# A change to a kernel

A Trainium2 kernel in raw Bass. Each change is traced through the code before it is run; then its result is given, and at the end why.

## The inputs

From the reference program:

~~~python
D_MODEL = 1024
BATCH = 1
SEQ = 256
DEPTH = 2
HEAD_DIM = 64
ROPE_DIM = HEAD_DIM // 4
ROPE_THETA = 500000.0
NORM_EPS = 1e-6
NEG_INF = -1e30
FORCE_SCORE = 1e6
NSA_HEADS = 8
NSA_KV_GROUPS = 2
NSA_HPG = NSA_HEADS // NSA_KV_GROUPS
CMP_LEN = 32
CMP_STRIDE = 16
SLC_BLOCK = 64
SLC_TOPK = 16
WINDOW = 512
FOX_HEADS = 8
Q_BLOCK = 128
SLC_SUB = 32
NSA_Q = NSA_HEADS * HEAD_DIM
NSA_KV = NSA_KV_GROUPS * HEAD_DIM
NSA_GATES = 3 * NSA_HEADS
FOX_W = FOX_HEADS * HEAD_DIM
A_SPLITS = (NSA_Q, NSA_KV, NSA_KV, NSA_KV, NSA_KV, NSA_KV, NSA_KV, NSA_GATES, FOX_W, FOX_W, FOX_W, FOX_HEADS)
IN_A_WIDTH = sum(A_SPLITS)
MIX_A_WIDTH = NSA_Q + FOX_W
GLA_HEADS = 4
GLA_DK = D_MODEL // 2
GLA_DV = D_MODEL
GLA_DK_HEAD = GLA_DK // GLA_HEADS
GLA_DV_HEAD = GLA_DV // GLA_HEADS
GLA_RANK = 16
GLA_TAU = 16.0
GLA_CHUNK = 64
C_SPLITS = (GLA_DK, GLA_DK, GLA_DV, GLA_DV, GLA_RANK)
IN_C_WIDTH = sum(C_SPLITS)
D_FF = ((8 * D_MODEL // 3 + 127) // 128) * 128
N_EXPERTS = 8
TOP_K = 2
~~~

The reference program's inputs, by name, type and shape:

~~~text
x: float32 [1, 256, 1024]
a_norm: float32 [1, 1024]
a_w_in: float32 [1, 1024, 2848]
a_q_norm: float32 [1, 64]
a_k_norm: float32 [1, 64]
a_pe_k: float32 [1, 32, 64]
a_pe_v: float32 [1, 32, 64]
a_cmp_k_w1: float32 [1, 2048, 64]
a_cmp_k_w2: float32 [1, 64, 64]
a_cmp_v_w1: float32 [1, 2048, 64]
a_cmp_v_w2: float32 [1, 64, 64]
a_gate_bias: float32 [1, 24]
a_fox_q_norm: float32 [1, 64]
a_fox_k_norm: float32 [1, 64]
a_fox_f_bias: float32 [1, 8]
a_w_out: float32 [1, 1024, 1024]
f_norm: float32 [1, 1024]
f_w_gate: float32 [1, 1024, 2816]
f_w_up: float32 [1, 1024, 2816]
f_w_down: float32 [1, 2816, 1024]
c_norm: float32 [1, 1024]
c_w_in: float32 [1, 1024, 3088]
c_w_a2: float32 [1, 16, 512]
c_b_a: float32 [1, 512]
c_o_norm: float32 [1, 256]
c_w_out: float32 [1, 1024, 1024]
m_norm: float32 [1, 1024]
m_router: float32 [1, 1024, 8]
m_w_gate: float32 [1, 8, 1024, 2816]
m_w_up: float32 [1, 8, 1024, 2816]
m_w_down: float32 [1, 8, 2816, 1024]
~~~

## The kernel

This version passes the check below. Parts that the changes do not touch are left out, as marked.

~~~python
from contextlib import ExitStack
import concourse.bass as bass
import numpy as np
from concourse import mybir
F32 = mybir.dt.float32
F32R = mybir.dt.float32r
BF16 = mybir.dt.bfloat16
I32 = mybir.dt.int32
U32 = mybir.dt.uint32
ALU = mybir.AluOpType
ACT = mybir.ActivationFunctionType
AX = mybir.AxisListType
P = 128
SEQ, DM = 256, 1024
NT = SEQ // P
NK = DM // P
# ... lines 17 to 24 left out
NCH = DFF // CH
BLK = 512
UB = 4
RAW = 6
# ... lines 29 to 35 stand in the diff
RING = 3
A_IN_CG, C_IN_CG = 6, 6
U_A_IN = 0
U_A_OUT = U_A_IN + A_IN_CG * NK // UB
U_FFN = U_A_OUT + 2 * NK // UB
CHUNK_UNITS = (NK + 4) // UB
U_C_IN = U_FFN + NCH * CHUNK_UNITS
U_C_OUT = U_C_IN + C_IN_CG * NK // UB
U_MOE = U_C_OUT + 2 * NK // UB
EXP_UNITS = NCH * CHUNK_UNITS
# ... lines 46 to 50 left out
C_ID, C_TRI, C_ONES, C_IOTA, C_LEV = 0, 128, 256, 384, 512
C_ROPE = C_LEV + 64 * (NLEV - 1)
C_CROPE = C_ROPE + NT * 32
C_CBIAS = C_CROPE + 32
C_CMASK = C_CBIAS + NT * 16
# ... lines 56 to 62 stand in the diff
R_ROUTER = R_BA + GH
R_A1 = R_ROUTER + NK * NE
R_PE = R_A1 + NK * 16
R_END = R_PE + 2 * 16
def constants():
# ... lines 68 to 87 left out
    for t in range(NT):
        seen = (ends[None, :] <= (t * P + i)[:, None])
        c[:, C_CBIAS + 16 * t:C_CBIAS + 16 * t + NCMP] = np.where(seen, 0.0, NEG)
# ... lines 91 to 96 stand in the diff
    return c
def masks():
    i = np.arange(P)
    m = np.zeros((P, 1024 + P), np.float32)
    late = np.where(i[:, None] >= i[None, :], 0.0, NEG)
    for h in range(4):
        m[:, h * P:(h + 1) * P] = late
    m[:, 512 + 128:512 + 256] = late
# ... lines 105 to 111 stand in the diff
            return ctx.enter_context(nc.sbuf_tensor(name, shape, dt))
        def sem(name):
            return ctx.enter_context(nc.semaphore(name))
        raw = sb("raw", [P, RAW, UB, BLK])
# ... lines 116 to 118 left out
        hn = sb("hn", [P, NT, DM])
        hT_hi = sb("hT_hi", [P, NK, SEQ], F32R)
        hT_lo = sb("hT_lo", [P, NK, SEQ], F32R)
        sw = sb("sw", [P, 384], F32R)
        cst = sb("cst", [P, C_END])
# ... lines 124 to 128 left out
        rstd = sb("rstd", [P, NT])
# ... lines 130 to 150 left out
        ident = cst[:, C_ID:C_ID + P]
        tri = cst[:, C_TRI:C_TRI + P]
        ones = cst[:, C_ONES:C_ONES + P]
        iota = cst[:, C_IOTA:C_IOTA + P]
        mident = msk[:, 1024:1024 + P]
        bank = [ctx.enter_context(nc.psum_tensor(f"bank{i}", [P, 512], F32)) for i in range(8)]
# ... lines 157 to 192 left out
        sums = c0(6 * 8).rearrange("p (s h) -> p s h", s=6)
# ... lines 194 to 227 left out
        hn_hi = sb("hn_hi", [P, NT, DM], F32R)
        hn_lo = sb("hn_lo", [P, NT, DM], F32R)
        y_hi = sb("y_hi", [P, DM], F32R)
        y_lo = sb("y_lo", [P, DM], F32R)
# ... lines 232 to 241 stand in the diff
        mx = cf(16).rearrange("p (t n) -> p t n", t=2)
        idf = cf(16).rearrange("p (t n) -> p t n", t=2)
        ee = cf(2)
        w12 = cf(4).rearrange("p (t n) -> p t n", t=2)
        oh = cf(2 * 16).rearrange("p (w t n) -> p w t n", w=2, t=2)
        gate = cf(24).rearrange("p (t n) -> p t n", t=2)
        slot = cf(24).rearrange("p (t n) -> p t n", t=2)
        picked = cf(16).rearrange("p (t n) -> p t n", t=2)
        cur = cf(4).rearrange("p (w t) -> p w t", w=2)
        over = cf(2 * NE).rearrange("p (w n) -> p w n", w=2)
# ... lines 252 to 257 stand in the diff
            hn_lo hn_hi y_hi xg_tmp xg_hi h2_hi m_h2_hi proj kc_psum kc blk hid hid_in tanh gelu cmp2
            cmp2_sb kcmp_ss kcmp_rstd kcmp kcmpT_psum kcmpT vrep vbd head_ss head_rstd head_done gate_z
            gate_e fox_z fox_l fox_lf cum aug headT_psum headT foxT_psum foxT cmp_s cmp_d cmp_e cmp_p
# ... lines 261 to 267 stand in the diff
            return sum(NT * NK if j in GAINED else NT * 2 for j in range(g))
        def gain_col(g, k):
            return R_ON + k % 2 if g == 4 else R_NORM + NK * GAINED[g] + k
# ... lines 271 to 284 left out
        X_MOE = 12
        def dense_g(c, half):
            return half if c == 0 else 3 * c - 1 + half
        def dense_d(c):
            return 4 + 3 * c if c < NCH - 1 else EXP_UNITS - 1
        def pos_g(c, half, fresh):
# ... lines 291 to 298 stand in the diff
            return (e - NE) * (16 * per_round) + 16 * (loads_before(sl, U_END) + pos // RAW + 1)
        block = ctx.enter_context(nc.Block())
        @block.sync
        def _(sp):
            def fetch(u):
                hole = sum(u >= at for at in HOLES)
                sp.dma_start(raw[:, u % RAW, :, :], w_d[u + hole, :, :].rearrange("p (b n) -> p b n", b=UB))\
                  .then_inc(s_loaded[u % RAW], 16)
            sp.dma_start(x[:, 0, :], x_d[0:P, :]).then_inc(S["x_in"], 16)
            sp.dma_start(cst[:, C_ID:C_ID + P], const_d[:, C_ID:C_ID + P]).then_inc(S["ident_in"], 16)
            sp.dma_start(sml[:, :], small_d[:, :]).then_inc(S["gain_in"], 16)
            fetch(0)
            sp.dma_start(x[:, 1, :], x_d[P:2 * P, :]).then_inc(S["x_in1"], 16)
            fetch(1)
            sp.dma_start(cst[:, C_ID + P:C_END], const_d[:, C_ID + P:C_END]).then_inc(S["const_in"], 16)
            fetch(2)
            for dst, src in ((arena[:, scr0:scr0 + 2176], comp_d[:, :]), (msk_bits[:, :], mask_d[:, :]),
                             (wa2[:, :], wa2_d[:, :])):
                sp.dma_start(dst, src).then_inc(S["late_in"], 16)
            for u in range(3, RAW):
                fetch(u)
            def stream(first, last, hole):
                with sp.Fori(first, last) as it:
                    for s_ in range(RAW):
                        sp.wait_ge(S["w_lo"], (it - 1) * RAW + s_ + 1)
                        sp.dma_start(raw[:, s_, :, :], w_d[bass.ds(it * RAW + (s_ + hole), 1), :, :]
                                     .rearrange("a p (b n) -> p (a b) n", b=UB)).then_inc(s_loaded[s_], 16)
            def single(u):
                sp.wait_ge(S["w_lo"], u - RAW + 1)
# ... lines 328 to 335 left out
            sp.wait_ge(S["route"], 1)
            n_over = sp.value_load(ovi[0:1, 0:1], min_val=0, max_val=OVER_ROUNDS)
            with sp.Fori(0, OVER_ROUNDS) as r:
                with sp.If(n_over > r):
                    who = sp.value_load(ovi[0:1, bass.ds(r + 1, 1)], min_val=0, max_val=NE - 1)
                    for i, at in enumerate(EXP_ORDER):
                        sp.wait_ge(S["w_lo"], r * EXP_UNITS + (U_END + max(0, i - RAW + 1)))
                        sl = (U_END + i) % RAW
                        sp.dma_start(raw[:, sl, :, :],
# ... lines 345 to 351 stand in the diff
        def _(pool):
            chain = [0]
            def link(ins):
                chain[0] += 1
                ins.then_inc(S["pool_chain"], 1)
                pool.wait_ge(S["pool_chain"], chain[0])
# ... lines 358 to 372 left out
            norm(1)
            norm(2)
            for t in range(NT):
# ... lines 376 to 381 stand in the diff
            def mm3(out_, a_hi, a_lo, b_hi, b_lo, start, stop):
                mm(out_, a_hi, b_hi, start=start, stop=False)
                mm(out_, a_hi, b_lo, start=False, stop=False)
# ... lines 385 to 409 left out
            def group(u0, cg, banks, width=BLK):
                for k in range(NK):
# ... lines 412 to 419 left out
                    if b % UB == UB - 1:
                        last.then_inc(S["units_used"], 1)
# ... lines 422 to 710 left out
            def group_with(u0, cg, banks, middle):
                for k in range(NK):
# ... lines 713 to 721 left out
                    if b % UB == UB - 1:
                        last.then_inc(S["units_used"], 1)
# ... lines 724 to 747 left out
            by_tile(U_C_OUT, 1, C_OUT_BANKS[1], None, (1, 2),
                    lambda: transposes(x, 5, 0, lambda half: pe.wait_ge(S["x_ready"], 8 + 1 + 2 * half)))
            transposes(x, 5, 1, lambda half: pe.wait_ge(S["x_ready"], 8 + 2 + 2 * half))
            keep_busy(3, 5)
            small_products(5, sw_router, bank[4][0:16, 0:SEQ]).then_inc(S["logitsT_psum"], 1)
# ... lines 753 to 759 left out
            pe.wait_ge(S["picked"], 1)
            mm(bank[1][:, 0:8], tri, picked[:, 0, :], start=True, stop=True)
            mm(bank[1][:, 8:16], ones, picked[:, 0, :], start=True, stop=False)
# ... lines 763 to 794 stand in the diff
                    pe.wait_ge(S["w_lo"], e * EXP_UNITS + (U_MOE + pos + 1))
                    sl = (base + pos) % SPLIT
                    return lambda b: (whi[:, sl, b, :], wlo[:, sl, b, :])
                def m_gate_up(c, half):
                    w = split_unit(pos_g(c, half, fresh))
                    tokens = slice(par * P, (par + 1) * P)
# ... lines 801 to 803 left out
                    last.then_inc(S["units_used"], 1)
                def m_hidden_T(c):
                    pe.wait_ge(S["m_hact"], e * NCH + (c + 1))
                    if c or not fresh:
                        pe.wait_ge(S["m_h2T"], e * NCH + c)
                    for j in range(2):
                        last = nc.tensor.transpose(bank[2][:, j * P:(j + 1) * P],
                                                   hact[:, (par + c) % 2, j * P:(j + 1) * P], ident)
                    last.then_inc(S["m_h2T_psum"], 1)
                def m_down(c):
# ... lines 814 to 820 stand in the diff
                            last = mm3(bank[4 + half][:, :], h2_hi[:, (par + c) % 2, j * P:(j + 1) * P],
                                       h2_lo[:, (par + c) % 2, j * P:(j + 1) * P], *w(2 * j + half),
# ... lines 823 to 831 stand in the diff
                        pe.wait_ge(S["m_hact"], e * NCH + (c - 1))
                    m_gate_up(c, 0)
# ... lines 834 to 873 stand in the diff
                    expert(e, U_END, 0, fresh=True, drain=True, second=True)
        @block.scalar
        def _(act):
            A = nc.scalar.activation
            def norm(n, t):
                if n == 0:
                    act.wait_ge(S[("x_in", "x_in1")[t]], 16)
                elif n == 2:
                    act.wait_ge(S["x_ready"], 4 + 2 * (t + 1))
                else:
                    act.wait_ge(S["x_ready"], (0, 0, 0, 8)[n] + 3 + t)
                A(hn[:, t, :], x[:, t, :], ACT.Square, accum_out=ss[:, t:t + 1]).then_inc(S["ss"], 1)
            def split(u):
                act.wait_ge(s_loaded[u % RAW], 16 * (u // RAW + 1))
                if u >= SPLIT:
                    act.wait_ge(S["units_used"], u - SPLIT + 1)
                nc.scalar.copy(whi[:, u % SPLIT, :, :], raw[:, u % RAW, :, :]).then_inc(S["w_hi"], 1)
            def turned(g, t):
                cols = slice(t * P, (t + 1) * P)
                for half in range(2):
                    src = bank[TURN_BANKS[g][t][half]]
                    act.wait_ge(S["hT_psum"], 4 * g + 2 * t + half + 1)
                    if g not in GAINED:
                        nc.scalar.copy(hT_hi[:, half * 4:half * 4 + 4, cols],
                                       src[:, :].rearrange("p (k n) -> p k n", k=4)).then_inc(S["hT_hi"], 1)
                        continue
                    for j in range(4):
                        k = half * 4 + j
                        gc = gain_col(g, k)
                        A(hT_hi[:, k, cols], src[:, j * P:(j + 1) * P], ACT.Copy, scale=sml[:, gc:gc + 1])\
                          .then_inc(S["hT_hi"], 1)
# ... lines 905 to 913 left out
            for parts, src in small_weights:
                nc.scalar.copy(parts[:, :, 0, :], src).then_inc(S["sw_hi"], 1)
            act.wait_ge(S["rstd"], 1)
# ... lines 917 to 1062 left out
            nc.scalar.copy(far, bank[LEVEL_BANKS[NLEV]][:, :]).then_inc(S["far_sb"], 1)
# ... lines 1064 to 1079 left out
            act.wait_ge(S["rstd"], 4)
            for t in range(NT):
                A(hn_hi[:, t, :], x[:, t, :], ACT.Copy, scale=rstd[:, t:t + 1]).then_inc(S["hn_hi"], 1)
# ... lines 1083 to 1096 stand in the diff
                    A(y_hi[:, half * BLK:(half + 1) * BLK], bank[4 + half][:, :], ACT.Copy, scale=gslot[:, 0:1])\
                      .then_inc(S["y_hi"], 1)
            def expert(e, base, par, loads, fresh=False, drain=False, second=False):
                def split_unit(pos):
                    if pos >= EXP_UNITS and drain:
                        return
                    u = base + pos
                    act.wait_ge(s_loaded[u % RAW], loads(pos))
                    act.wait_ge(S["units_used"],
                                e * EXP_UNITS + (U_MOE + (max(pos - SPLIT + 1, 0) if second else pos - SPLIT + 1)))
                    nc.scalar.copy(whi[:, u % SPLIT, :, :], raw[:, u % RAW, :, :]).then_inc(S["w_hi"], 1)
                def hidden_turned(c):
# ... lines 1109 to 1151 stand in the diff
                with act.If(n_over > e - NE):
                    expert(e, U_END, 0, lambda pos: loads_over(e, pos), fresh=True, drain=True, second=True)
        @block.vector
        def _(dve):
            V = nc.vector
            chain = [0]
            def link(ins):
                chain[0] += 1
                ins.then_inc(S["dve_chain"], 1)
                dve.wait_ge(S["dve_chain"], chain[0])
            def bc(ap, axis, n):
                a = ap.unsqueeze(axis)
                shape = list(a.shape)
                shape[axis] = n
                return a.to_broadcast(shape)
            def split(u):
                dve.wait_ge(S["w_hi"], u + 1)
                V.tensor_tensor(wlo[:, u % SPLIT, :, :], raw[:, u % RAW, :, :], whi[:, u % SPLIT, :, :].bitcast(F32),
                                ALU.subtract).then_inc(S["w_lo"], 1)
            def turned(g, t):
                cols = slice(t * P, (t + 1) * P)
                for half in range(2):
                    src = bank[TURN_BANKS[g][t][half]]
                    if g not in GAINED:
                        at = (slice(None), slice(half * 4, half * 4 + 4), cols)
                        dve.wait_ge(S["hT_hi"], turned_at(g, t, half * 4))
                        V.tensor_tensor(hT_lo[at], src[:, :].rearrange("p (k n) -> p k n", k=4),
                                        hT_hi[at].bitcast(F32), ALU.subtract).then_inc(S["hT"], 1)
                        continue
                    dve.wait_ge(S["hT_hi"], turned_at(g, t, half * 4 + 3))
# ... lines 1182 to 1187 left out
            def residual(u0, cg, t, banks, tiles):
                if t == 0:
                    dve.wait_ge(S["tile0"], tiles)
                else:
                    dve.wait_ge(S["units_used"], u0 + 2 * (cg + 1))
                xs = x[:, t, cg * BLK:(cg + 1) * BLK]
                V.tensor_tensor(xs, xs, bank[banks[cg][t]][:, :], ALU.add).then_inc(S["x_ready"], 1)
# ... lines 1195 to 1214 left out
            def four(buf, nh):
                return buf[:, 0:NT * nh * 16].rearrange("p (t h d) -> p t h d", t=NT, h=nh)
# ... lines 1217 to 1233 left out
            for v in range(2):
                for g in range(NG):
                    first = kc2[:, v, g, :].rearrange("p (m j w) -> p j m w", j=8, w=2)[:, :, :, 0]
# ... lines 1237 to 1414 left out
            for t in range(NT):
                dve.wait_ge(S["first_rows"] if t == 0 else S["units_used"], 1 if t == 0 else U_C_IN)
                for half in range(2):
                    xs = x[:, t, half * BLK:(half + 1) * BLK]
                    V.tensor_tensor(xs, xs, bank[4 + 2 * t + half][:, :], ALU.add).then_inc(S["x_ready"], 1)
# ... lines 1420 to 1542 left out
            V.tensor_copy(hact[0:16, 0, :], bank[4][0:16, 0:SEQ]).then_inc(S["logitsT"], 1)
# ... lines 1544 to 1552 left out
            V.tensor_tensor(ee, mx[:, :, 1], mx[:, :, 0], ALU.subtract).then_inc(S["gap"], 1)
# ... lines 1554 to 1557 left out
            V.tensor_tensor(picked, oh[:, 0, :, :], oh[:, 1, :, :], ALU.add).then_inc(S["picked"], 1)
            def gates():
# ... lines 1560 to 1574 left out
            def overflow():
# ... lines 1576 to 1580 left out
                for col in (slot, gate):
                    link(V.tensor_tensor(ovt, bc(col[:, :, 0:NE], 2, R), bc(osel, 1, NT), ALU.mult))
                    link(V.tensor_reduce(col[:, :, NE:NE + R], ovt, AX.X, ALU.add))
                link(V.tensor_scalar(slot[:, :, NE:NE + R], slot[:, :, NE:NE + R], -float(CAP), None, ALU.add))
# ... lines 1585 to 1621 stand in the diff
                        return
                    u = base + pos
                    dve.wait_ge(S["w_hi"], e * EXP_UNITS + (U_MOE + pos + 1))
                    V.tensor_tensor(wlo[:, u % SPLIT, :, :], raw[:, u % RAW, :, :],
                                    whi[:, u % SPLIT, :, :].bitcast(F32), ALU.subtract).then_inc(S["w_lo"], 1)
                def hidden_lower(c):
                    dve.wait_ge(S["m_h2_hi"], e * NCH + (c + 1))
# ... lines 1629 to 1643 stand in the diff
                                    bank[(par + c) % 2][:, CH:2 * CH], ALU.mult).then_inc(S["m_hact"], 1)
# ... lines 1645 to 1677 stand in the diff
                with dve.If(n_over > e - NE):
                    expert(e, U_END, 0, fresh=True, drain=True, second=True)
def pack_blocks(w):
    rows, cols = w.shape
# ... lines 1682 to 1691 left out
    return np.concatenate([np.concatenate([g, u], axis=3), d], axis=1)
# ... lines 1693 to 1697 left out
    return np.array([o[0] for o in order]), np.array([o[1] for o in order])
def layout(inp):
# ... lines 1700 to 1703 left out
    first = pack_blocks(np.concatenate([kc, vc, ksl, kwn], axis=1))
# ... lines 1705 to 1714 left out
    for e in range(NE):
        blocks = pack_ffn(a(inp["m_w_gate"])[0, e], a(inp["m_w_up"])[0, e], a(inp["m_w_down"])[0, e])
        units = blocks.reshape(NCH, CHUNK_UNITS, UB, P, BLK).transpose(0, 1, 3, 2, 4).reshape(NCH, CHUNK_UNITS, P, -1)
        at = U_MOE + e * EXP_UNITS
        for i, first in enumerate((at, at + 1, at + 8)):
            stream[first:first + EXP_UNITS:CHUNK_UNITS] = units[:, i]
    small = np.zeros((P, R_END), np.float32)
    for at, name in ((R_QN, "a_q_norm"), (R_KN, "a_k_norm"), (R_FQ, "a_fox_q_norm"), (R_FK, "a_fox_k_norm"),
                     (R_GB, "a_gate_bias"), (R_FB, "a_fox_f_bias")):
# ... lines 1724 to 1731 left out
    for v, name in enumerate(("a_pe_k", "a_pe_v")):
        small[:, R_PE + 16 * v:R_PE + 16 * (v + 1)] = a(inp[name])[0].reshape(16, P).T
    comp = np.zeros((P, 2176), np.float32)
    for v, c in enumerate("kv"):
# ... lines 1736 to 1749 stand in the diff
    import concourse.bacc as bacc
    from concourse.bass_utils import run_bass_kernel_spmd
    nc = bacc.Bacc("TRN2", target_bir_lowering=False, num_devices=1)
    arrays = {k: np.ascontiguousarray(v) for k, v in layout(inputs).items()}
# ... lines 1754 to 1759 stand in the diff
~~~

## The check

Each version is built for the chip and then run in the instruction-level simulator with its race detector on. The run must end, and the outputs must be finite and agree with the reference within bounds. A version can fail by a data race, a semaphore race, a deadlock, NaN or inf, wrong values, a read of memory that it has not written, or a refusal by the build. The simulator fills memory that was never written with NaN and refuses most reads of bytes that still belong to an earlier tile. The race detector takes semaphore waits and drains, with what follows from them, as order. Queue order serves between TensorE's matmuls and transposes, except in the row-tile case below; on another engine it does not order a compute instruction's write after an earlier compute instruction's read, whatever the distance. It also counts as data races, when nothing orders them, two engines on one PSUM bank and 32-partition quadrant, reads included; two matmuls from different row tiles of one tiling mode into one bank and quadrant; and two Pool instructions in which different Q7 cores both read or both write the same 16 partitions, the cores being counted from each operand's start partition. A wait on an engine's compute instruction covers its earlier compute instructions. Most reads of SBUF or PSUM bytes last written under another tensor's name are refused, padding included.

## Change 1, to the kernel above

~~~diff
--- before.py
+++ after.py
@@ -29,7 +29,9 @@
 SPLIT = 3
 NE = 8
 CAP = 128
-SCATTER, TURN, GATHER = 2, 4, 6
+TURN, GATHER = 4, 6
+Y_NONE = (NE - 1) * CAP
+TABLE = (NE + 4) * CAP
 OVER_ROUNDS = 3
 GH = 4
 NLEV = 7
@@ -56,7 +58,9 @@
 C_HMASK = C_CMASK + NT * 16
 C_REP = C_HMASK + 8
 C_FOLD = C_REP + 2 * P
-C_END = C_FOLD + NE
+C_DUMP = C_FOLD + NE
+C_TOK = C_DUMP + 4
+C_END = C_TOK + NT
 R_QN, R_KN, R_FQ, R_FK, R_ON, R_GB, R_FB = 0, 64, 128, 192, 256, 258, 282
 R_NORM = 290
 R_BA = R_NORM + 4 * NK
@@ -91,6 +95,10 @@
         c[:, C_CMASK + 16 * t:C_CMASK + 16 * t + NCMP] = seen
     c[:, C_HMASK:C_HMASK + 8] = i[:, None] // 16 == np.arange(8)[None, :]
     c[:, C_FOLD:C_FOLD + NE] = i[:, None] % NE == np.arange(NE)[None, :]
+    for w in range(4):
+        c[:, C_DUMP + w] = NE * CAP + w * P + i
+    for t in range(NT):
+        c[:, C_TOK + t] = (t * P + i).astype(np.int32).view(np.float32)
     for g in range(NG):
         rep = (i[:, None] == i[None, :] % 16) & (i[None, :] // 64 == g) & (i[:, None] < NCMP)
         c[:, C_REP + g * P:C_REP + (g + 1) * P] = rep
@@ -105,7 +113,7 @@
     m[:, 512 + 384:512 + 512] = late
     m[:, 1024:1024 + P] = np.eye(P)
     return (m.view(np.uint32) >> 16).astype(np.uint16)
-def trunk(nc, x_d, w_d, const_d, mask_d, small_d, comp_d, wa2_d, out_d):
+def trunk(nc, x_d, w_d, const_d, mask_d, small_d, comp_d, wa2_d, row_d, out_d):
     ctx = ExitStack()
     with ctx:
         def sb(name, shape, dt=F32):
@@ -232,10 +240,17 @@
         disp = sb("disp", [P, NT, P], F32R)
         combT = sb("combT", [P, NT, P], F32R)
         gslot = sb("gslot", [P, 1])
-        mtab = sb("mtab", [P, 400])
+        ybuf = sb("ybuf", [P, DM])
+        picks = sb("picks", [P, 4, DM])
+        mtab = sb("mtab", [P, 600])
+        tokens_d = nc.dram_tensor("tokens", (SEQ, DM), F32, kind="Internal").ap()
+        sums_d = nc.dram_tensor("sums", (Y_NONE + 1, DM), F32, kind="Internal").ap()
+        table_d = nc.dram_tensor("table", (TABLE, 1), I32, kind="Internal").ap()
+        hng, norm_row, zero_row = picks[:, 0:NT, :], picks[:, 3, :], picks[0:1, 2, :]
         tab_at = [0]
         def cf(n):
             a_ = mtab[:, tab_at[0]:tab_at[0] + n]
+            assert tab_at[0] + n <= 600
             tab_at[0] += n
             return a_
         lg = cf(16).rearrange("p (t n) -> p t n", t=2)
@@ -252,6 +267,12 @@
         osel = cf(OVER_ROUNDS * NE).rearrange("p (r n) -> p r n", r=OVER_ROUNDS)
         ovt = cf(NT * OVER_ROUNDS * NE).rearrange("p (t r n) -> p t r n", t=NT, r=OVER_ROUNDS)
         ovf = cf(4)
+        spot = cf(2 * 16).rearrange("p (w t n) -> p w t n", w=2, t=2)
+        which, pos, rank_of, fits, aim, kept, w_kept = (cf(4) for _ in range(7))
+        table_at, sums_at = cf(4).bitcast(I32), cf(4).bitcast(I32)
+        tab_zero = cf(TABLE // P).bitcast(I32)
+        slot_token = cf(NE).bitcast(I32)
+        token_id = cst[:, C_TOK:C_TOK + NT].bitcast(I32)
         NAMES = """x_in x_in1 ident_in gain_in const_in tile0 late_in w_hi w_lo units_used x_ready ss rstd root_diag roots_psum roots
             hT_psum hT_hi hT sw_hi sw_lo
             dve_chain act_chain pool_chain
@@ -261,7 +282,8 @@
             cmp_pT_psum cmp_pT cmp_o scores rowmax probs probsT_psum probsT pv o_done gu silu hact h2T_psum
             h2T a1 a1_sb z zb absz soft logd decay gla_qk gla_vr lev lev_copy lev_psum lev_taken far_sb gla_o gla_ss
             gla_rstd mixed first_rows logitsT_psum logitsT logits gap gap_exp picked rank route disp
-            combT_psum combT rows_psum rows xg_psum xg cur m_silu m_hact m_h2T_psum m_h2T ysb scat out""".split()
+            combT_psum combT rows_psum rows xg_psum xg cur m_silu m_hact m_h2T_psum m_h2T ysb scat out
+            norm_row zeroed tables_zero hng tokens_out table_at table_out slot_token rows_even rows_odd y_out y_stored sums_at picks_in""".split()
         S = {n: sem(n) for n in NAMES}
         s_loaded = [sem(f"loaded{i}") for i in range(RAW)]
         def turned_before(g):
@@ -291,8 +313,6 @@
             return (2 * c if fresh and c < 2 else 3 * c - 2) + half
         def pos_d(c, drain):
             return EXP_UNITS - NCH + c if drain and c >= NCH - 2 else 3 * c + 6
-        def loads_main(e, base, pos):
-            return e * (16 * EXP_UNITS // RAW) + 16 * ((base + pos) // RAW + 1)
         def loads_over(e, pos):
             sl = (U_END + pos) % RAW
             per_round = len(range(pos % RAW, EXP_UNITS, RAW))
@@ -345,7 +365,7 @@
                                      w_d[bass.ds(who * EXP_UNITS + (U_MOE + at), 1), :, :]
                                      .rearrange("a p (b n) -> p (a b) n", b=UB)).then_inc(s_loaded[sl], 16)
             for t in range(NT):
-                sp.wait_ge(S["x_ready"], n_over * 4 + (X_MOE + 4 * NE - 2 * (NT - 1 - t)))
+                sp.wait_ge(S["x_ready"], n_over * 4 + (X_MOE + 8 - 2 * (NT - 1 - t)))
                 sp.dma_start(out_d[t * P:(t + 1) * P, :], x[:, t, :]).then_inc(S["out"], 16)
             sp.wait_ge(S["out"], NT * 16)
         @block.gpsimd
@@ -376,6 +396,46 @@
                 pool.wait_ge(S["gla_ss"], GH * (t + 1))
                 inv_root(ors[:, t * GH:(t + 1) * GH], oss[:, t * GH:(t + 1) * GH], 256, GH, "gla_rstd")
             norm(3)
+            pool.wait_ge(S["hn_hi"], NT)
+            nc.gpsimd.dma_start(norm_row, row_d[:, :]).then_inc(S["norm_row"], 16)
+            nc.gpsimd.memset(tab_zero, 0).then_inc(S["zeroed"], 1)
+            nc.gpsimd.memset(zero_row, 0.0).then_inc(S["zeroed"], 1)
+            pool.wait_ge(S["zeroed"], 2)
+            nc.gpsimd.dma_start(table_d.rearrange("(p n) o -> p (n o)", p=P), tab_zero).then_inc(S["tables_zero"], 16)
+            nc.gpsimd.dma_start(sums_d[Y_NONE:Y_NONE + 1, :], zero_row).then_inc(S["tables_zero"], 16)
+            pool.wait_ge(S["tables_zero"], 32)
+            pool.wait_ge(S["table_at"], 1)
+            for w in range(2):
+                for t in range(NT):
+                    nc.gpsimd.indirect_dma_start(table_d[:, :],
+                                                 bass.IndirectOffsetOnAxis(table_at[:, 2 * w + t:2 * w + t + 1], 0),
+                                                 token_id[:, t:t + 1], None).then_inc(S["table_out"], 16)
+            pool.wait_ge(S["table_out"], 64)
+            nc.gpsimd.dma_start(slot_token, table_d[0:NE * CAP, :].rearrange("(p e) o -> p (e o)", e=NE))\
+              .then_inc(S["slot_token"], 16)
+            pool.wait_ge(S["hng"], NT)
+            for t in range(NT):
+                nc.gpsimd.dma_start(tokens_d[t * P:(t + 1) * P, :], hng[:, t, :]).then_inc(S["tokens_out"], 16)
+            pool.wait_ge(S["tokens_out"], 16 * NT)
+            pool.wait_ge(S["slot_token"], 16)
+            def fetch_rows(n):
+                pool.wait_ge(S["xg_psum"], 2 * (n - 1))
+                nc.gpsimd.indirect_dma_start(hn[:, n % 2, :], None, tokens_d[:, :],
+                                             bass.IndirectOffsetOnAxis(slot_token[:, n:n + 1], 0))\
+                  .then_inc(S[("rows_even", "rows_odd")[n % 2]], 16)
+            fetch_rows(1)
+            fetch_rows(2)
+            for e in range(NE - 1):
+                pool.wait_ge(S["y_out"], 2 * (e + 1))
+                nc.gpsimd.dma_start(sums_d[0:Y_NONE, :].rearrange("(p e) d -> e p d", e=NE - 1)[e], ybuf[:, :]).then_inc(S["y_stored"], 16)
+                if e + 3 < NE:
+                    fetch_rows(e + 3)
+            pool.wait_ge(S["sums_at"], 1)
+            pool.wait_ge(S["y_stored"], 16 * (NE - 1))
+            for i in range(4):
+                nc.gpsimd.indirect_dma_start(picks[:, i, :], None, sums_d[:, :],
+                                             bass.IndirectOffsetOnAxis(sums_at[:, i:i + 1], 0))\
+                  .then_inc(S["picks_in"], 16)
         @block.tensor
         def _(pe):
             mm = nc.tensor.matmul
@@ -763,32 +823,32 @@
             mm(bank[1][:, 8:16], tri, picked[:, 1, :], start=False, stop=True)
             mm(bank[1][:, 16:24], ones, picked[:, 0, :], start=True, stop=False)
             mm(bank[1][:, 16:24], ones, picked[:, 1, :], start=False, stop=True).then_inc(S["rank"], 1)
-            def gather_rows(e):
-                pe.wait_ge(S["disp"], e + 2)
+            def gather_rows(j, k):
+                pe.wait_ge(S["disp"], k + 1)
                 for half in range(2):
                     c = slice(half * BLK, (half + 1) * BLK)
                     for t in range(NT):
                         mm(bank[6 + half][:, :], disp[:, t, :], hn_hi[:, t, c], start=(t == 0), stop=False)
                         last = mm(bank[6 + half][:, :], disp[:, t, :], hn_lo[:, t, c], start=False, stop=(t == NT - 1))
                     last.then_inc(S["rows_psum"], 1)
-            def gather(e, half):
-                pe.wait_ge(S["rows"], (e + 1) * 2 + (half + 1))
-                if half or not isinstance(e, int) or e >= 0:
-                    pe.wait_ge(S["xg_tmp"], (e + 1) * 2 + half)
+            def turn_rows(half, rows, b):
                 for j in range(4):
                     c = slice((half * 4 + j) * P, (half * 4 + j + 1) * P)
-                    last = nc.tensor.transpose(bank[3][:, j * P:(j + 1) * P], hn[:, 0, c], ident)
+                    last = nc.tensor.transpose(bank[b][:, j * P:(j + 1) * P], hn[:, rows, c], ident)
                 last.then_inc(S["xg_psum"], 1)
-            def scatter(e, quarters, banks=SCATTER_BANKS):
-                for i in quarters:
+            def gather(j, half):
+                pe.wait_ge(S["rows"], j * 2 + half + 1)
+                if half:
+                    pe.wait_ge(S["xg_tmp"], j * 2 + 1)
+                turn_rows(half, 0, 3)
+            def scatter(kth):
+                for i in range(4):
                     t, half = i // 2, i % 2
                     if i < 2:
-                        pe.wait_ge(S["ysb"], e * 2 + (half + 1))
-                    elif banks[i] == banks[i - 2]:
-                        pe.wait_ge(S["x_ready"], e * 4 + (X_MOE + i - 1))
-                    mm(bank[banks[i]][:, :], combT[:, t, :], y_hi[:, half * BLK:(half + 1) * BLK],
+                        pe.wait_ge(S["ysb"], kth * 2 + half + 1)
+                    mm(bank[DRAIN_BANKS[i]][:, :], combT[:, t, :], y_hi[:, half * BLK:(half + 1) * BLK],
                        start=True, stop=False)
-                    mm(bank[banks[i]][:, :], combT[:, t, :], y_lo[:, half * BLK:(half + 1) * BLK],
+                    mm(bank[DRAIN_BANKS[i]][:, :], combT[:, t, :], y_lo[:, half * BLK:(half + 1) * BLK],
                        start=False, stop=True).then_inc(S["scat"], 1)
             def expert(e, base, par, fresh=False, drain=False, second=False):
                 def split_unit(pos):
@@ -814,7 +874,7 @@
                     w = split_unit(pos_d(c, drain))
                     pe.wait_ge(S["m_h2T"], e * NCH + (c + 1))
                     if c == 0 and not fresh:
-                        pe.wait_ge(S["ysb"], e * 2)
+                        pe.wait_ge(S["y_out"], e * 2)
                     first, final = c in (0,), c % NCH == NCH - 1
                     for j in range(2):
                         for half in range(2):
@@ -823,9 +883,9 @@
                                        first and j == 0, final and j == 1)
                     last.then_inc(S["units_used"], 1)
                 if second:
-                    gather_rows(e - 1)
-                    gather(e - 1, 0)
-                    gather(e - 1, 1)
+                    gather_rows(e - NE + 1, e - NE + 2)
+                    gather(e - NE + 1, 0)
+                    gather(e - NE + 1, 1)
                 pe.wait_ge(S["xg"], (e + 1) * 2)
                 for c in range(NCH):
                     if c >= 2 or not fresh:
@@ -834,40 +894,35 @@
                     m_gate_up(c, 1)
                     if c or not fresh:
                         m_hidden_T(c - 1)
-                    if not fresh and c in (SCATTER, SCATTER + 1):
-                        scatter(e - 1, (0, 1) if c == SCATTER else (2, 3))
-                    if c == TURN:
-                        pe.wait_ge(S["x_ready"], e * 4 + X_MOE)
-                        pe.wait_ge(S["cur"], e * 2 + 2)
+                    if drain and c == TURN:
+                        pe.wait_ge(S["disp"], e - NE + 3)
+                        pe.wait_ge(S["cur"], (e - NE + 2) * 2 + 2)
                         for t in range(NT):
                             nc.tensor.transpose(bank[6][:, t * P:(t + 1) * P], disp[:, t, :].bitcast(F32), ident)
                         for t in range(NT):
                             last = mm(bank[6][:, 2 * P:2 * P + 1], disp[:, t, :].bitcast(F32), cur[:, 1, t:t + 1],
                                       start=(t == 0), stop=(t == NT - 1))
                         last.then_inc(S["combT_psum"], 1)
-                    if not drain and c == GATHER:
-                        gather_rows(e)
                     if not drain and c in (GATHER + 1, GATHER + 2):
-                        gather(e, c - GATHER - 1)
+                        half = c - GATHER - 1
+                        pe.wait_ge(S[("rows_even", "rows_odd")[(e + 1) % 2]], 16 * ((e + 2) // 2))
+                        turn_rows(half, (e + 1) % 2, (3, 7)[half])
                     if c >= 2 or not fresh:
                         m_down(c - 2)
                 if drain:
                     m_hidden_T(NCH - 1)
                     m_down(NCH - 2)
                     m_down(NCH - 1)
-                    pe.wait_ge(S["combT"], e + 1)
-                    scatter(e, range(4), DRAIN_BANKS)
+                    pe.wait_ge(S["combT"], e - NE + 2)
+                    scatter(e - NE + 1)
             keep_busy(4, 5)
             pe.wait_ge(S["hn_lo"], 2)
-            gather_rows(-1)
-            gather(-1, 0)
-            gather(-1, 1)
+            gather_rows(0, 0)
+            gather(0, 0)
+            gather(0, 1)
             keep_busy(7, 5)
-            expert(0, U_MOE, 0, fresh=True)
-            with pe.Fori(1, NE - 1, 2) as e:
-                expert(e, U_MOE + EXP_UNITS, 1)
-                expert(e + 1, U_MOE + 2 * EXP_UNITS, 0)
-            expert(NE - 1, U_MOE + (NE - 1) * EXP_UNITS, 1, drain=True)
+            for e in range(NE):
+                expert(e, U_MOE + e * EXP_UNITS, e % 2, fresh=(e == 0), drain=(e == NE - 1))
             n_over = pe.value_load(ovi[0:1, 0:1], min_val=0, max_val=OVER_ROUNDS)
             with pe.Fori(NE, NE + OVER_ROUNDS) as e:
                 with pe.If(n_over > e - NE):
@@ -1083,14 +1138,25 @@
             split(U_MOE + 2)
             act.wait_ge(S["gap"], 1)
             A(ee, ee, ACT.Exp).then_inc(S["gap_exp"], 1)
-            def gathered_rows(e):
+            def gathered_rows(j):
                 for half in range(2):
-                    act.wait_ge(S["rows_psum"], (e + 1) * 2 + (half + 1))
+                    act.wait_ge(S["rows_psum"], j * 2 + half + 1)
                     nc.scalar.copy(hn[:, 0, half * BLK:(half + 1) * BLK], bank[6 + half][:, :]).then_inc(S["rows"], 1)
-            def gathered(e, par, half):
-                act.wait_ge(S["xg_tmp"], (e + 1) * 2 + (half + 1))
+            def gathered(j, par, half):
+                act.wait_ge(S["xg_tmp"], j * 2 + half + 1)
                 nc.scalar.copy(hT_hi[:, half * 4:half * 4 + 4, par * P:(par + 1) * P],
                                esc[:, half, :].rearrange("p (k n) -> p k n", k=4)).then_inc(S["xg_hi"], 1)
+            def fetched(n, half):
+                act.wait_ge(S["xg_psum"], n * 2 + half + 1)
+                par = n % 2
+                nc.scalar.copy(hT_hi[:, half * 4:half * 4 + 4, par * P:(par + 1) * P],
+                               bank[(3, 7)[half]][:, :].rearrange("p (k n) -> p k n", k=4)).then_inc(S["xg_hi"], 1)
+            def store_sums(e):
+                act.wait_ge(S["units_used"], U_MOE + (e + 1) * EXP_UNITS)
+                if e:
+                    act.wait_ge(S["y_stored"], 16 * e)
+                for half in range(2):
+                    nc.scalar.copy(ybuf[:, half * BLK:(half + 1) * BLK], bank[4 + half][:, :]).then_inc(S["y_out"], 1)
             def final_sums(e, used):
                 act.wait_ge(S["units_used"], used)
                 for half in range(2):
@@ -1109,43 +1175,38 @@
                     act.wait_ge(S["m_h2T_psum"], e * NCH + (c + 1))
                     nc.scalar.copy(h2_hi[:, (par + c) % 2, :], bank[2][:, 0:CH]).then_inc(S["m_h2_hi"], 1)
                 if second:
-                    gathered_rows(e - 1)
-                    gathered(e - 1, par, 0)
-                    gathered(e - 1, par, 1)
+                    gathered_rows(e - NE + 1)
+                    gathered(e - NE + 1, par, 0)
+                    gathered(e - NE + 1, par, 1)
                     for pos in range(SPLIT):
                         split_unit(pos)
                 for c in range(NCH):
                     if c == 2 and not fresh:
-                        final_sums(e - 1, e * EXP_UNITS + (U_MOE + pos_d(-1, drain) + 1))
+                        store_sums(e - 1)
                     split_unit(pos_g(c, 0, fresh) + SPLIT)
                     act.wait_ge(S["units_used"], e * EXP_UNITS + (U_MOE + pos_g(c, 1, fresh) + 1))
                     A(sg[:, (par + c) % 2, :], bank[(par + c) % 2][:, 0:CH], ACT.Silu).then_inc(S["m_silu"], 1)
                     split_unit(pos_g(c, 1, fresh) + SPLIT)
                     if c or not fresh:
                         hidden_turned(c - 1)
-                    if c == TURN:
-                        act.wait_ge(S["combT_psum"], e + 1)
+                    if drain and c == TURN:
+                        act.wait_ge(S["combT_psum"], e - NE + 2)
                         nc.scalar.copy(gslot[:, :], bank[6][:, 2 * P:2 * P + 1])
                         nc.scalar.copy(combT[:, :, :], bank[6][:, 0:2 * P].rearrange("p (t n) -> p t n", t=NT))\
                           .then_inc(S["combT"], 1)
                     if not drain and c in (GATHER + 2, GATHER + 3):
-                        gathered(e, 1 - par, c - GATHER - 2)
+                        fetched(e + 1, c - GATHER - 2)
                     if c >= 2 or not fresh:
                         split_unit(pos_d(c - 2, drain) + SPLIT)
-                    if not drain and c == GATHER:
-                        gathered_rows(e)
                 if drain:
                     hidden_turned(NCH - 1)
                     final_sums(e, (e + 1) * EXP_UNITS + U_MOE)
-            gathered_rows(-1)
-            gathered(-1, 0, 0)
-            gathered(-1, 0, 1)
-            expert(0, U_MOE, 0, lambda pos: loads_main(0, U_MOE, pos), fresh=True)
-            with act.Fori(1, NE - 1, 2) as e:
-                expert(e, U_MOE + EXP_UNITS, 1, lambda pos: loads_main(e - 1, U_MOE + EXP_UNITS, pos))
-                expert(e + 1, U_MOE + 2 * EXP_UNITS, 0, lambda pos: loads_main(e - 1, U_MOE + 2 * EXP_UNITS, pos))
-            last = U_MOE + (NE - 1) * EXP_UNITS
-            expert(NE - 1, last, 1, lambda pos: loads_main(0, last, pos), drain=True)
+            gathered_rows(0)
+            gathered(0, 0, 0)
+            gathered(0, 0, 1)
+            for e in range(NE):
+                first = U_MOE + e * EXP_UNITS
+                expert(e, first, e % 2, lambda pos: 16 * ((first + pos) // RAW + 1), fresh=(e == 0), drain=(e == NE - 1))
             act.wait_ge(S["route"], 1)
             n_over = act.value_load(ovi[0:1, 0:1], min_val=0, max_val=OVER_ROUNDS)
             with act.Fori(NE, NE + OVER_ROUNDS) as e:
@@ -1585,37 +1646,71 @@
                 link(V.tensor_tensor(osel, osel, bc(iota[:, 0:NE], 1, R), ALU.mult))
                 link(V.tensor_reduce(ovf[:, 1:1 + R], osel, AX.X, ALU.add))
                 V.tensor_copy(ovi[:, :], ovf[0:1, :]).then_inc(S["route"], 1)
-            def prepare(e, before_gates=None):
-                V.tensor_copy(cur[:, 0, :].unsqueeze(2), slot[:, :, bass.ds(e + 1, 1)]).then_inc(S["cur"], 1)
-                dve.wait_ge(S["cur"], (e + 1) * 2 + 1)
+            def prepare(col, k, before_gates=None):
+                V.tensor_copy(cur[:, 0, :].unsqueeze(2), slot[:, :, bass.ds(col, 1)]).then_inc(S["cur"], 1)
+                dve.wait_ge(S["cur"], k * 2 + 1)
                 V.tensor_scalar(disp[:, 0, :], iota, cur[:, 0, 0:1], None, ALU.is_equal)
                 V.tensor_scalar(disp[:, 1, :], iota, cur[:, 0, 1:2], None, ALU.is_equal).then_inc(S["disp"], 1)
                 if before_gates is not None:
                     before_gates()
-                V.tensor_copy(cur[:, 1, :].unsqueeze(2), gate[:, :, bass.ds(e + 1, 1)]).then_inc(S["cur"], 1)
-            def gathered(e, half):
-                dve.wait_ge(S["xg_psum"], (e + 1) * 2 + (half + 1))
+                V.tensor_copy(cur[:, 1, :].unsqueeze(2), gate[:, :, bass.ds(col, 1)]).then_inc(S["cur"], 1)
+            def positions():
+                def four(a_):
+                    return a_.rearrange("p (w t) -> p w t", w=2)
+                own = slot[:, :, 0:NE]
+                link(V.tensor_tensor(spot, oh, bc(own, 1, 2), ALU.mult))
+                link(V.tensor_reduce(four(rank_of), spot, AX.X, ALU.add))
+                link(V.tensor_tensor(spot, oh, bc(bc(iota[:, 0:NE], 1, NT), 1, 2), ALU.mult))
+                link(V.tensor_reduce(four(which), spot, AX.X, ALU.add))
+                link(V.scalar_tensor_tensor(pos, rank_of, float(NE), which, ALU.mult, ALU.add))
+                link(V.tensor_scalar(fits, rank_of, float(CAP), None, ALU.is_lt))
+                dump = cst[:, C_DUMP:C_DUMP + 4]
+                link(V.tensor_tensor(aim, pos, dump, ALU.subtract))
+                link(V.tensor_tensor(aim, aim, fits, ALU.mult))
+                V.tensor_tensor(table_at, aim, dump, ALU.add).then_inc(S["table_at"], 1)
+                link(V.scalar_tensor_tensor(kept, which, float(NE - 1), fits, ALU.is_lt, ALU.mult))
+                link(V.tensor_tensor(pos, pos, rank_of, ALU.subtract))
+                link(V.scalar_tensor_tensor(pos, pos, float(-Y_NONE), kept, ALU.add, ALU.mult))
+                V.tensor_scalar(sums_at, pos, float(Y_NONE), None, ALU.add).then_inc(S["sums_at"], 1)
+                link(V.tensor_tensor(four(w_kept), four(kept), w12.rearrange("p t w -> p w t"), ALU.mult))
+            def normed(t):
+                dve.wait_ge(S["norm_row"], 16)
+                V.scalar_tensor_tensor(hng[:, t, :], x[:, t, :], rstd[:, t:t + 1], norm_row, ALU.mult, ALU.mult)\
+                 .then_inc(S["hng"], 1)
+            def combine(w, t):
+                i = 2 * w + t
+                dve.wait_ge(S["picks_in"], 64)
+                dve.wait_ge(S["x_ready"], X_MOE + i)
+                V.scalar_tensor_tensor(x[:, t, :], picks[:, i, :], w_kept[:, i:i + 1], x[:, t, :], ALU.mult, ALU.add)\
+                 .then_inc(S["x_ready"], 1)
+            def gathered(j, half):
+                dve.wait_ge(S["xg_psum"], half + 1 if j is None else (j + NE - 1) * 2 + half + 1)
                 gc = R_NORM + NK * 3 + 4 * half
                 V.tensor_tensor(esc[:, half, :].rearrange("p (k n) -> p k n", k=4),
                                 bank[3][:, :].rearrange("p (k n) -> p k n", k=4),
                                 bc(sml[:, gc:gc + 4], 2, P), ALU.mult).then_inc(S["xg_tmp"], 1)
-            def gathered_lower(e, par, half):
+            def gathered_lower(n, par, half):
                 at = (slice(None), slice(half * 4, half * 4 + 4), slice(par * P, (par + 1) * P))
-                dve.wait_ge(S["xg_hi"], (e + 1) * 2 + (half + 1))
+                dve.wait_ge(S["xg_hi"], n * 2 + half + 1)
                 V.tensor_tensor(hT_lo[at], esc[:, half, :].rearrange("p (k n) -> p k n", k=4),
                                 hT_hi[at].bitcast(F32), ALU.subtract).then_inc(S["xg"], 1)
-            def sums_lower(e):
+            def fetched_lower(n, half):
+                at = (slice(None), slice(half * 4, half * 4 + 4), slice(n % 2 * P, (n % 2 + 1) * P))
+                dve.wait_ge(S["xg_hi"], n * 2 + half + 1)
+                V.tensor_tensor(hT_lo[at], bank[(3, 7)[half]][:, :].rearrange("p (k n) -> p k n", k=4),
+                                hT_hi[at].bitcast(F32), ALU.subtract).then_inc(S["xg"], 1)
+            def sums_lower(kth):
                 for half in range(2):
-                    dve.wait_ge(S["y_hi"], e * 2 + (half + 1))
+                    dve.wait_ge(S["y_hi"], kth * 2 + half + 1)
                     ys = slice(half * BLK, (half + 1) * BLK)
                     V.scalar_tensor_tensor(y_lo[:, ys], bank[4 + half][:, :], gslot[:, 0:1], y_hi[:, ys].bitcast(F32),
                                            ALU.mult, ALU.subtract).then_inc(S["ysb"], 1)
-            def scattered(e, quarters, banks=SCATTER_BANKS):
-                for i in quarters:
+            def scattered(kth):
+                for i in range(4):
                     t, half = i // 2, i % 2
-                    dve.wait_ge(S["scat"], e * 4 + (i + 1))
+                    dve.wait_ge(S["scat"], kth * 4 + i + 1)
                     xs = x[:, t, half * BLK:(half + 1) * BLK]
-                    V.tensor_tensor(xs, xs, bank[banks[i]][:, :], ALU.add).then_inc(S["x_ready"], 1)
+                    V.tensor_tensor(xs, xs, bank[DRAIN_BANKS[i]][:, :], ALU.add).then_inc(S["x_ready"], 1)
             def expert(e, base, par, fresh=False, drain=False, second=False):
                 def split_unit(pos):
                     if pos >= EXP_UNITS and drain:
@@ -1629,15 +1724,13 @@
                     V.tensor_tensor(h2_lo[:, (par + c) % 2, :], bank[2][:, 0:CH],
                                     h2_hi[:, (par + c) % 2, :].bitcast(F32), ALU.subtract).then_inc(S["m_h2T"], 1)
                 if second:
-                    prepare(e - 1)
+                    prepare(e, e - NE + 2)
                     for half in range(2):
-                        gathered(e - 1, half)
-                        gathered_lower(e - 1, par, half)
+                        gathered(e - NE + 1, half)
+                        gathered_lower(e, par, half)
                     for pos in range(SPLIT):
                         split_unit(pos)
                 for c in range(NCH):
-                    if c == 2 and not fresh:
-                        sums_lower(e - 1)
                     split_unit(pos_g(c, 0, fresh) + SPLIT)
                     dve.wait_ge(S["m_silu"], e * NCH + (c + 1))
                     V.tensor_tensor(hact[:, (par + c) % 2, :], sg[:, (par + c) % 2, :],
@@ -1645,33 +1738,33 @@
                     split_unit(pos_g(c, 1, fresh) + SPLIT)
                     if c or not fresh:
                         hidden_lower(c - 1)
-                    if not drain and c == TURN + 1:
-                        dve.wait_ge(S["combT"], e + 1)
-                        prepare(e)
+                    if fresh and not drain:
+                        if c == 0:
+                            positions()
+                        if c in (1, 2):
+                            normed(c - 1)
+                        if c == TURN + 1:
+                            dve.wait_ge(S["rows_psum"], 2)
+                            prepare(NE - 1, 1)
+                    if drain and not fresh and c in (6, 7, 8, 9):
+                        combine((c - 6) // 2, c % 2)
                     if not drain and c in (GATHER + 2, GATHER + 3):
-                        gathered_lower(e, 1 - par, c - GATHER - 2)
+                        fetched_lower(e + 1, c - GATHER - 2)
                     if c >= 2 or not fresh:
                         split_unit(pos_d(c - 2, drain) + SPLIT)
-                    if not fresh and c in (SCATTER, SCATTER + 1):
-                        scattered(e - 1, (0, 1) if c == SCATTER else (2, 3))
-                    if not drain and c in (GATHER + 1, GATHER + 2):
-                        gathered(e, c - GATHER - 1)
                 if drain:
                     hidden_lower(NCH - 1)
-                    sums_lower(e)
-                    scattered(e, range(4), DRAIN_BANKS)
-            prepare(-1, gates)
+                    sums_lower(e - NE + 1)
+                    scattered(e - NE + 1)
+            prepare(0, 0, gates)
             split(U_MOE + 2)
-            gathered(-1, 0)
-            gathered_lower(-1, 0, 0)
-            gathered(-1, 1)
-            gathered_lower(-1, 0, 1)
+            gathered(None, 0)
+            gathered_lower(0, 0, 0)
+            gathered(None, 1)
+            gathered_lower(0, 0, 1)
             overflow()
-            expert(0, U_MOE, 0, fresh=True)
-            with dve.Fori(1, NE - 1, 2) as e:
-                expert(e, U_MOE + EXP_UNITS, 1)
-                expert(e + 1, U_MOE + 2 * EXP_UNITS, 0)
-            expert(NE - 1, U_MOE + (NE - 1) * EXP_UNITS, 1, drain=True)
+            for e in range(NE):
+                expert(e, U_MOE + e * EXP_UNITS, e % 2, fresh=(e == 0), drain=(e == NE - 1))
             dve.wait_ge(S["route"], 1)
             n_over = dve.value_load(ovi[0:1, 0:1], min_val=0, max_val=OVER_ROUNDS)
             with dve.Fori(NE, NE + OVER_ROUNDS) as e:
@@ -1736,14 +1829,15 @@
         comp[:, 1024 * v:1024 * (v + 1)] = a(inp[f"a_cmp_{c}_w1"])[0].reshape(16, P, HD).transpose(1, 0, 2).reshape(P, -1)
         comp[0:HD, 2048 + HD * v:2048 + HD * (v + 1)] = a(inp[f"a_cmp_{c}_w2"])[0]
     return {"x": a(inp["x"])[0], "weights": stream, "constants": constants(), "masks": masks(), "small": small,
-            "compress": comp, "w_a2": np.tile(a(inp["c_w_a2"])[0], (2, 1))}
+            "compress": comp, "w_a2": np.tile(a(inp["c_w_a2"])[0], (2, 1)),
+            "norm_row": np.tile(a(inp["m_norm"])[0], (P, 1))}
 ARENA = 15616
 GAINED = {0: 0, 2: 1, 3: 2, 4: None, 5: 3}
 TURN_BANKS = {0: ((0, 1), (2, 3)), 1: ((0, 1), (2, 3)), 2: ((2, 3), (4, 5)), 3: ((0, 1), (2, 3)),
               4: ((0, 1), (2, 3)), 5: ((0, 1), (2, 3))}
 A_OUT_BANKS, C_OUT_BANKS = ((4, 5), (6, 7)), ((6, 4), (7, 5))
 LEVEL_BANKS = (6, 7, 4, 5, 6, 7, 4, 5)
-SCATTER_BANKS, DRAIN_BANKS = (6, 7, 6, 7), (6, 7, 0, 1)
+DRAIN_BANKS = (6, 7, 0, 1)
 GLA_BANKS = (6, 7, 4, 5)
 SCORE_BANKS = (0, 1, 6)
 def kernel(**inputs):
@@ -1754,6 +1848,7 @@
     d = {k: nc.dram_tensor("in_" + k, v.shape, mybir.dt.from_np(v.dtype), kind="ExternalInput").ap()
          for k, v in arrays.items()}
     out = nc.dram_tensor("out", (SEQ, DM), F32, kind="ExternalOutput").ap()
-    trunk(nc, d["x"], d["weights"], d["constants"], d["masks"], d["small"], d["compress"], d["w_a2"], out)
+    trunk(nc, d["x"], d["weights"], d["constants"], d["masks"], d["small"], d["compress"], d["w_a2"],
+          d["norm_row"], out)
     r = run_bass_kernel_spmd(nc, [{"in_" + k: v for k, v in arrays.items()}], core_ids=[0])
     return r.results[0]["out"].reshape(1, SEQ, DM)
~~~

### Trace

**Step 1. Hunks in order.**
- Constants: `SCATTER` goes. `Y_NONE` = 896 and `TABLE` = 1536 arrive.
- `cst` gains 4 `C_DUMP` columns and 2 `C_TOK` columns.
- `trunk` takes `row_d`. New `ybuf`, `picks`, `mtab` of 600, DRAM `tokens_d`, `sums_d`, `table_d`, small tables, 14 semaphores.
- SP: final `x_ready` target changes.
- Pool: zero tables, scatter token ids, store normed rows, fetch rows per expert, store sums, gather picks.
- PE: experts unrolled; `turn_rows` into banks 3 and 7; `scatter` only in drain.
- ACT: `fetched`, `store_sums`.
- DVE: `positions`, `normed`, `combine`, `fetched_lower`; `prepare` gets column and ordinal.
- Layout and kernel: `norm_row` input, `SCATTER_BANKS` removed.

**Step 2. Is the index arithmetic right?** `pos` = rank·8 + which, `table_at` = (pos − dump)·fits + dump. Dump values are 1024 + w·128 + i for four columns, so 1024..1535, inside 1536 and unique. `slot_token` views the table as `"(p e) o -> p (e o)"` with e=8, so entry [p, e] is rank p of expert e, which agrees. For sums, pos − rank = rank·7 + which, and the store's `"(p e) d -> e p d"` with e=7 writes row p·7+e. A pick that does not fit, or is expert 7, goes to row 896, zeroed from `zero_row`. Its weight `w_kept` is 0 as well.

**Step 3. Is every indexed DRAM row written first?** `table_d` is zeroed in full, [128,12], and `tables_zero` ≥ 32 is waited before the scatters. Empty slots name token 0, a valid row. `sums_d` rows 0..895 come from seven stores of 128 rows, and the gather waits `16 * (NE - 1)`. `tokens_out` ≥ 32 precedes the first fetch. `token_id` lies in `cst`; DVE uses the same DMA's columns before it increments `table_at`, which Pool waits on.

**Step 4. DVE chain in `positions`.** Every intermediate is under `link`, except `table_at` and `sums_at`, whose readers wait on their own semaphores. `spot`, `aim` and `pos` are rewritten only after a link on their last reader. Operands reach three free dimensions, as in `ovt`. `w_kept` is linked before `combine`.

**Step 5. mtab.** Printed old pieces come to 246 columns; the new ones are 32 + 28 + 8 + 12 + 8 = 88. The unseen pieces fitted within 400, so at most 488 of 600. The SBUF total cannot be formed, since the lines before `hn_hi` are left out.

**Step 6. Overlays in `picks`.** `hng` is planes 0 and 1, `zero_row` plane 2, `norm_row` plane 3. The picks DMAs overwrite them. The zero row's DMA was waited by `tables_zero`; `hng` ≥ 2 covers DVE's reads of `norm_row`, and `tokens_out` the reads of `hng`. The two memsets both start at partition 0, so the same Q7 core serves each partition.

**Step 7. Fetch ring `hn[:, n % 2, :]`.** Fetch n waits `xg_psum` ≥ 2(n−1). n=1: 0, and hn's earlier users lie behind `hn_hi` and `hng`. n=2: 2, after expert 0's turns from plane 0. n=3: 4, after rows 1 were turned. PE waits 16·((e+2)//2): e=0 odd 16, e=1 even 16, e=2 odd 32, e=6 odd 64. Fetches 1 and 2 may be in flight together but have separate semaphores, as the Trainium skill's DMA page asks when it warns about two DMAs sharing one.

**Step 8. Does `store_sums` wait too little?** It waits `units_used` ≥ U_MOE + (e+1)·33. With NCH = 11, the last down block of expert e−1 sits at `pos_d(-1)` = 3 of expert e, so U_MOE + 33e + 4 is needed; the removed call asked exactly that. The new wait by itself would let ACT read banks 4 and 5 during PE writes. However, in ACT's c=1 trip of expert e, `split_unit(pos_d(-1) + SPLIT)` is pos 6, which waits 33e + U_MOE + 6 − 3 + 1, the +4. That wait precedes the c==2 store on ACT's queue, for e = 1 through 7. So the read is ordered, and PE's first overwrite waits `y_out` ≥ 2e.

**Step 9. `ybuf`.** ACT waits `y_stored` ≥ 16e before store e. Pool's store e waits `y_out` ≥ 2(e+1). These alternate, so the stores are serial.

**Step 10. Banks 3 and 7.** PE writes them at c=7 and 8. ACT reads after `xg_psum` 2n+half+1, and DVE after `xg_hi`, so one bank never has two readers at once. The next write follows `xg` ≥ 2(e+1) at the next expert. Bank 7's earlier use, `gather_rows(0, 0)`, was released by `rows`. The target half of `hT_hi` was last read by expert e−1, earlier on PE than the turn.

**Step 11. Counts into the overflow rounds.** `xg_psum` and `xg_hi` reach 2 + 14 = 16; e=8 waits 17 and 18. `rows`, `rows_psum` and `xg_tmp` stand at 2; j=1 waits 3. `disp` is 2 at expert 7, whose TURN waits 2; e=8 waits 3. `cur` is 4, then 6. `combT` waits 1, then 2; `scat` and `ysb` use kth 0, then 1. All agree. The dropped `xg_tmp` wait for bank 3 is covered by the preceding expert's `xg` wait.

**Step 12. `prepare(NE - 1, 1)` at c=5 of expert 0.** It overwrites `disp` after `rows_psum` ≥ 2, so PE has finished reading; the `cur` wait of 3 orders the rest.

**Step 13. `combine` and output.** c = 6..9 give i = 0..3, waiting 12..15 and incrementing to 16. `scattered(0)` adds 4, to 20; SP waits 18 and 20. Its RAW on x runs through `ysb`, PE and `scat`. Banks 0 and 1 in the drain are free through `m_hact` waits in `m_hidden_T(10)`; bank 6 through `combT`.

**Step 14. Deadlock.** PE at expert 0, c=7 needs fetch 1, which needs `hng` (DVE c=1, 2) and `table_at` (c=0), neither depending on that turn. Fetch e+3 follows the store in expert e+1, and is needed in expert e+2. Picks need the store of expert 6, made at ACT's c=2 of expert 7, before DVE's c=6. No cycle.

**Step 15. Four scatters into `table_d` in flight.** They are unordered among themselves. The Trainium skill requires unique indices within one DMA, and they are unique across all four as well, so no byte is written twice. How the detector bounds an indirect destination is not shown.

**Step 16. Weighing.** No fault was found. The riskiest access is ACT's read of banks 4 and 5 in `store_sums`, closed by `split_unit(pos_d(c - 2, drain) + SPLIT)` at c=1. What remains is the unseen space total and the scatters. The forecast is a pass.

Verdict before the run: it passes the check (chance of passing: 74 in 100).

### Result

The version passed the check. It also gave the right result on a Trainium2 chip.

## Why change 1 passed

A near version failed with a semaphore race:

~~~text
SemaphoreRace: PE (I-3741) waits for semaphore $232 rows_in >= 16, which can be met by Pool (I-682) (incremented it to 16) and also by Pool (I-686) (incremented it to 32): on hardware the wait may pass after either.
~~~

From that version to this one (the hunks that bear on the fault; 4 others are left out):

~~~diff
--- before.py
+++ after.py
@@ -284,5 +284,5 @@
             gla_rstd mixed first_rows logitsT_psum logitsT logits gap gap_exp picked rank route disp
             combT_psum combT rows_psum rows xg_psum xg cur m_silu m_hact m_h2T_psum m_h2T ysb scat out
-            norm_row zeroed tables_zero hng tokens_out table_at table_out slot_token rows_in y_out y_stored sums_at picks_in""".split()
+            norm_row zeroed tables_zero hng tokens_out table_at table_out slot_token rows_even rows_odd y_out y_stored sums_at picks_in""".split()
         S = {n: sem(n) for n in NAMES}
         s_loaded = [sem(f"loaded{i}") for i in range(RAW)]
@@ -423,10 +423,10 @@
                 nc.gpsimd.indirect_dma_start(hn[:, n % 2, :], None, tokens_d[:, :],
                                              bass.IndirectOffsetOnAxis(slot_token[:, n:n + 1], 0))\
-                  .then_inc(S["rows_in"], 16)
+                  .then_inc(S[("rows_even", "rows_odd")[n % 2]], 16)
             fetch_rows(1)
             fetch_rows(2)
             for e in range(NE - 1):
                 pool.wait_ge(S["y_out"], 2 * (e + 1))
-                nc.gpsimd.dma_start(sums_d[0:Y_NONE, :].rearrange("(p e) d -> e p d", e=NE)[e], ybuf[:, :]).then_inc(S["y_stored"], 16)
+                nc.gpsimd.dma_start(sums_d[0:Y_NONE, :].rearrange("(p e) d -> e p d", e=NE - 1)[e], ybuf[:, :]).then_inc(S["y_stored"], 16)
                 if e + 3 < NE:
                     fetch_rows(e + 3)
@@ -906,5 +906,5 @@
                     if not drain and c in (GATHER + 1, GATHER + 2):
                         half = c - GATHER - 1
-                        pe.wait_ge(S["rows_in"], 16 * (e + 1))
+                        pe.wait_ge(S[("rows_even", "rows_odd")[(e + 1) % 2]], 16 * ((e + 2) // 2))
                         turn_rows(half, (e + 1) % 2, (3, 7)[half])
                     if c >= 2 or not fresh:
~~~

It could most easily have broken in the row fetches. Pool issues `fetch_rows(1)` with no real wait (`xg_psum` ≥ 0) and `fetch_rows(2)` once `xg_psum` reaches 2, which expert 0's own turns give before experts start. So both DMAs can be in flight when PE, at `c == 7` of expert 0, waits for rows 1.

The near version gave both `.then_inc(S["rows_in"], 16)` and waited `16 * (e + 1)`. Its message says `rows_in >= 16` can be met by Pool (I-682) or Pool (I-686); only `fetch_rows` raises that semaphore, so the increments to 16 and to 32 are fetches 1 and 2. The checker's rule for equal DMA increments like these: one that a `>=` wait does not count must be ordered after the wait or after the increments that the wait counts, and fetch 2's increment is ordered after neither. The DMA page gives the chip side: two in-flight DMAs on one semaphore let early engine completions of the later fill the count.

Here `S[("rows_even", "rows_odd")[n % 2]]` separates neighbours. Within a parity, `pool.wait_ge(S["xg_psum"], 2 * (n - 1))` serializes: fetch 3 waits for 4, reached only after rows 1 were turned, so PE had passed `rows_odd` ≥ 16. Fetch 7 waits for 12, and PE waits `rows_odd` ≥ 64. Each value therefore has one possible source. No chip run of the near version is shown.

The trace in hindsight. The forecast was right. Step 7 decided it: separate semaphores for fetches 1 and 2, and fetch 3 held until `xg_psum` is 4. Recounted: 14 new semaphores, 246 + 88 columns in `mtab`, the `+4` of step 8, 17 and 18 in step 11, 18 and 20 in step 13. Step 7's remark that hn's earlier users "lie behind `hn_hi` and `hng`" rests partly on left-out lines, as does NCH = 11 in step 8. The pass settles the space total left open in step 5, and the checker raised nothing against the four unordered scatters of step 15; the chip run gave right values.

To carry over. When prefetch DMAs run two deep, check that no two in flight raise the same semaphore unless the wait asks for the total of them all (as with `table_out` and `picks_in` here), and that each reuse of a semaphore is issued only after the consumer has passed its previous wait, or after the increments which that wait counts have arrived.
